# A change to a kernel

A Trainium2 kernel in Tile. Each change is traced through the code before it is run; then its result is given, and at the end why.

## The inputs

From the reference program:

~~~python
D_MODEL = 1024
BATCH = 1
SEQ = 256
DEPTH = 1
RET_HEADS = 4
RET_DV = D_MODEL // RET_HEADS
RET_DK = RET_DV // 2
RET_CHUNK = 128
SC_WIDTH = D_MODEL
CONV_WIDTH = 3
NSA_DH = 64
NSA_HEADS = D_MODEL // NSA_DH
NSA_KV_HEADS = 4
NSA_HPG = NSA_HEADS // NSA_KV_HEADS
CMP_BLOCK = 32
CMP_STRIDE = 16
CMP_HIDDEN = 256
SLC_BLOCK = 64
N_SELECT = 16
WINDOW = 512
Q_CHUNK = 64
D_FF = ((8 * D_MODEL // 3 + 127) // 128) * 128
N_BRANCH = 3
EPS = 1e-6
NEG = -1e30
FORCE = 1e6
RET_QK_W = RET_HEADS * RET_DK
RET_V_W = RET_HEADS * RET_DV
NSA_Q_W = NSA_HEADS * NSA_DH
NSA_KV_W = NSA_KV_HEADS * NSA_DH
IN_SPLITS = (RET_QK_W, RET_QK_W, RET_V_W, RET_V_W, SC_WIDTH, SC_WIDTH, SC_WIDTH,
             NSA_Q_W, 6 * NSA_KV_W, 3 * NSA_HEADS, N_BRANCH * D_MODEL)
IN_WIDTH = sum(IN_SPLITS)
IN_OFFSETS = tuple(np.cumsum(IN_SPLITS)[:-1].tolist())
kernel_name = 'hybrid_retention_shortconv_nsa_block'
_drawn_inputs = setup_inputs
def setup_inputs(seed: int = 0) -> dict:
    key = jax.random.key(seed)
    ks = jax.random.split(key, 17)
    nrm = jax.random.normal
    f32 = jnp.float32
    return {
        'x': nrm(ks[0], (BATCH, SEQ, D_MODEL), f32),
        'attn_norm_w': 1.0 + 0.02 * nrm(ks[1], (DEPTH, D_MODEL), f32),
        'w_in': nrm(ks[2], (DEPTH, D_MODEL, IN_WIDTH), f32) * D_MODEL ** -0.5,
        'ret_norm_w': 1.0 + 0.02 * nrm(ks[3], (DEPTH, RET_V_W), f32),
        'w_ret_out': nrm(ks[4], (DEPTH, RET_V_W, D_MODEL), f32) * RET_V_W ** -0.5,
        'sc_conv_w': nrm(ks[5], (DEPTH, CONV_WIDTH, SC_WIDTH), f32) * CONV_WIDTH ** -0.5,
        'w_sc_out': nrm(ks[6], (DEPTH, SC_WIDTH, D_MODEL), f32) * SC_WIDTH ** -0.5,
        'nsa_cmp_pos': 0.02 * nrm(ks[7], (DEPTH, 2, CMP_BLOCK, NSA_DH), f32),
        'nsa_cmp_w1': nrm(ks[8], (DEPTH, 2, CMP_BLOCK * NSA_DH, CMP_HIDDEN), f32) * (CMP_BLOCK * NSA_DH) ** -0.5,
        'nsa_cmp_w2': nrm(ks[9], (DEPTH, 2, CMP_HIDDEN, NSA_DH), f32) * CMP_HIDDEN ** -0.5,
        'w_nsa_out': nrm(ks[10], (DEPTH, NSA_Q_W, D_MODEL), f32) * NSA_Q_W ** -0.5,
        'w_mix_out': nrm(ks[11], (DEPTH, D_MODEL, D_MODEL), f32) * D_MODEL ** -0.5,
        'ffn_norm_w': 1.0 + 0.02 * nrm(ks[12], (DEPTH, D_MODEL), f32),
        'w_ffn_up': nrm(ks[13], (DEPTH, D_MODEL, 2 * D_FF), f32) * D_MODEL ** -0.5,
        'ffn_conv_w': nrm(ks[14], (DEPTH, CONV_WIDTH, 2 * D_FF), f32) * CONV_WIDTH ** -0.5,
        'w_ffn_down': nrm(ks[15], (DEPTH, D_FF, D_MODEL), f32) * D_FF ** -0.5,
        'final_norm_w': 1.0 + 0.02 * nrm(ks[16], (D_MODEL,), f32),
    }
def setup_inputs(seed=0):
    import zlib
    import numpy as np
    out = dict(_drawn_inputs(seed))
    spreads = {}
    factors = {'ret_norm_w': 8.0, 'nsa_cmp_pos': 39.574, 'ffn_norm_w': 4.457, 'final_norm_w': 8.161}
    for name, (base, spread) in spreads.items():
        noise = np.random.default_rng([zlib.crc32(name.encode()), seed]).standard_normal(out[name].shape)
        drawn = base * np.exp(spread * noise) if base else spread * noise
        out[name] = __import__('jax').numpy.asarray(drawn.astype(out[name].dtype))
    for name, factor in factors.items():
        out[name] = (out[name] * factor).astype(out[name].dtype)
    return out
~~~

## The kernel

This version passes the check below.

~~~python
import math
from contextlib import ExitStack
import numpy as np
import concourse.bass as bass
import concourse.tile as tile
from concourse import mybir
from concourse._compat import with_exitstack
from concourse.masks import make_identity
F32 = mybir.dt.float32
F32R = mybir.dt.float32r
AF = mybir.ActivationFunctionType
OP = mybir.AluOpType
AX = mybir.AxisListType
PSUM = bass.MemoryType.PSUM
S = 256
D = 1024
KB = 8
NEG = -1e30
BIG = 3.0e38
EPS = 1e-6
NF = 22
RQ, RK, RV, RG = 0, 512, 1024, 2048
SB, SC, SX, NQ = 3072, 4096, 5120, 6144
KC, VC, KS, VS, KW, VW = 7168, 7424, 7680, 7936, 8192, 8448
NG, MG = 8704, 8752
CV_ATT, CV_RET, CV_FFN, CV_SC, CV_FC, CV_POS, CV_W2K, CV_W2V = 0, 8, 16, 24, 48, 180, 212, 468
CV_N = 596
CM_Z, CM_T, CM_C0, CM_C1, CM_ANY, CM_BLK, CM_SEL = 0, 128, 384, 400, 416, 418, 422
CM_N = 486
def _schedule():
    p = []
    p += [("kc", 0), ("vc", 0), ("ks", 0), ("kw", 0)]
    p += [("w1", i) for i in range(4)]
    p += [("nq", g) for g in range(4)]
    p += [("scx", j) for j in range(8)] + [("sb", j) for j in range(4)]
    p += [("rq", i) for i in range(2)] + [("rk", i) for i in range(2)]
    p += [("rv", i) for i in range(4)] + [("rg", i) for i in range(4)]
    p += [("mg", i) for i in range(12)]
    p += [("o_sc", i) for i in range(4)] + [("o_nsa", i) for i in range(4)] + [("o_ret", i) for i in range(4)]
    p += [("mix", i) for i in range(4)]
    p += [("up", j) for j in range(NF)] + [("dn", j) for j in range(NF // 2)]
    return p
_ORDER = _schedule()
_INDEX = {k: i for i, k in enumerate(_ORDER)}
@with_exitstack
def kernel_body(
    ctx: ExitStack,
    tc: tile.TileContext,
    xT: bass.AP,
    xt: bass.AP,
    wp: bass.AP,
    wv: bass.AP,
    cv: bass.AP,
    fin: bass.AP,
    cm: bass.AP,
    rc: bass.AP,
    out: bass.AP,
):
    nc = tc.nc
    V, A, T, G = nc.vector, nc.scalar, nc.tensor, nc.gpsimd
    def f32(ap):
        return ap.bitcast(F32)
    def pool(name, **kw):
        return tc.tile_pool(name=name, bufs=1, reuse_waits="tile", **kw)
    keep = ctx.enter_context(pool("keep"))
    wpool = ctx.enter_context(pool("wpool"))
    psum = ctx.enter_context(tc.tile_pool(name="psum", bufs=1, space=PSUM))
    mix_es = ctx.enter_context(ExitStack())
    def bank(tag):
        t = psum.tile([128, 512], F32, tag=tag, name=f"ps_{tag}", bufs=3 if tag == "mm" else 5)
        return t
    ident = keep.tile([128, 128], F32, name="ident")
    cvt = keep.tile([128, CV_N], F32, name="cvt")
    cmt = keep.tile([128, CM_N], F32, name="cmt")
    mhalf = keep.tile([128, 2], F32, name="mhalf")
    rethalf = keep.tile([128, 8], F32, name="rethalf")
    RAWB, SPB = 4, 5
    def ring(p, nb):
        def get():
            return [p.tile([128, 1024], F32R, tag=n, name=n, bufs=nb) for n in ("whi", "wlo")]
        return [get] * nb
    splitters, count = ring(wpool, SPB), [0]
    class Item:
        def __init__(self, srcs, consume, pull=0):
            self.srcs, self.consume, self.pull = srcs, consume, pull
            self.raw, self.parts = [], []
        def load(self):
            for ap, n in self.srcs:
                r = wpool.tile([128, 1024], F32, tag="raw", name="raw", bufs=RAWB)
                nc.sync.dma_start(r[:, :n], ap)
                self.raw.append(r)
        def split(self):
            for (ap, n), r in zip(self.srcs, self.raw):
                hi, lo = splitters[count[0] % len(splitters)]()
                count[0] += 1
                A.copy(hi[:, :n], r[:, :n])
                V.tensor_sub(lo[:, :n], r[:, :n], f32(hi[:, :n]))
                self.parts.append((hi, lo))
    def halves(name, i):
        w = wp[_INDEX[(name, i)]]
        return [(w[:, 0:1024], 1024), (w[:, 1024:2048], 1024)]
    def then(it, f, before=False):
        old = it.consume
        def go(parts):
            if before:
                f()
            old(parts)
            if not before:
                f()
        it.consume = go
        return it
    def piece(name, i, consume, **kw):
        return Item(halves(name, i), consume, **kw)
    def mm(o, l, r, start, stop):
        T.matmul(o, l, r, start=start, stop=stop, skip_group_check=True)
    def mm3(o, l, r, start, stop):
        (lh, ll), (rh, rl) = l, r
        mm(o, lh, rh, start, False)
        mm(o, lh, rl, False, False)
        mm(o, ll, rh, False, stop)
    pending = []
    def later(f):
        pending.append(f)
    def stream(items, gen=None, la=2, ls=1):
        n = len(items)
        for i in range(-la, n):
            if 0 <= i + la < n and not items[i + la].raw:
                items[i + la].load()
            if 0 <= i + ls < n and not items[i + ls].parts:
                items[i + ls].split()
            if i < 0:
                continue
            due = pending[:]
            pending.clear()
            items[i].consume(items[i].parts)
            for f in due:
                f()
            for _ in range(items[i].pull):
                if gen is not None:
                    next(gen, None)
    def f_consume(act, evac, kmajor=False):
        def go(parts):
            ah, al = act() if callable(act) else act
            ps = bank("mm")
            order = [(b, k) for k in range(KB) for b in range(2)] if kmajor else [(b, k) for b in range(2) for k in range(KB)]
            for n, (b, k) in enumerate(order):
                hi, lo = parts[b]
                c = slice(k * 128, (k + 1) * 128)
                o = ps[:, b * 256 : (b + 1) * 256]
                start = n == 0 if kmajor else k == 0
                mm3(o, (hi[:, c], lo[:, c]), (ah[:, k, :], al[:, k, :]), start, k == KB - 1)
            evac(ps)
        return go
    def t_pair(name, i0, act, evac, **kw):
        ah, al = act
        st = {}
        def go(half):
            def run(parts):
                for t in range(2):
                    if half == 0:
                        st[t] = bank("mm")
                    for q, (hi, lo) in enumerate(parts):
                        for kk in range(2):
                            k = half * 4 + q * 2 + kk
                            c = slice(kk * 512, (kk + 1) * 512)
                            a = slice(t * 128, (t + 1) * 128)
                            mm3(st[t], (ah[:, k, a], al[:, k, a]), (hi[:, c], lo[:, c]), k == 0, k == KB - 1)
                    if half == 1:
                        evac(t, st[t])
            return run
        return [piece(name, i0, go(0), **kw), piece(name, i0 + 1, go(1), **kw)]
    yp = mix_es.enter_context(pool("yp"))
    hT = [yp.tile([128, KB, S], F32R, tag=n, name=n) for n in ("hTh", "hTl")]
    M = []
    rstd = yp.tile([128, S], F32, name="rstd")
    ones = yp.tile([128, 128], F32, name="ones")
    xT_s = yp.tile([128, KB, S], F32, tag="ysch", name="xT_s")
    xw = [yp.tile([128, KB, S], F32R, tag=n, name=n) for n in ("ynsah", "ynsal")]
    sq = yp.tile([128, KB, S], F32, tag="yscl", name="sq")
    attn_w = yp.tile([128, KB], F32, name="attn_w")
    nc.scalar.dma_start(attn_w, cv[:, CV_ATT : CV_ATT + KB])
    V.memset(mhalf, -0.5)
    warm = yp.tile([128, 2], F32, name="warm")
    A.activation(warm, mhalf, AF.Exp)
    V.memset(ones, 1.0)
    make_identity(nc, ident)
    def attw(k):
        return attn_w[:, k : k + 1]
    def head_load(c):
        nc.sync.dma_start(xT_s[:, 2 * c : 2 * c + 2, :], xT[:, 2 * c : 2 * c + 2, :])
    def head_chunk(c):
        for k in range(2 * c, 2 * c + 2):
            A.activation(xw[0][:, k, :], xT_s[:, k, :], AF.Copy, scale=attw(k))
            V.scalar_tensor_tensor(
                xw[1][:, k, :], xT_s[:, k, :], attw(k), f32(xw[0][:, k, :]), op0=OP.mult, op1=OP.subtract
            )
    def head_square(c):
        cs = slice(2 * c, 2 * c + 2)
        A.activation(sq[:, cs, :], xT_s[:, cs, :], AF.Square)
    def row_rstd(ps, rs):
        V.tensor_scalar(rs, ps, 1.0 / D, EPS, op0=OP.mult, op1=OP.add)
        G.tensor_tensor(rs, rs, mhalf, op=OP.pow)
    def spread(rs, tmp, dst):
        pb = bank("aux")
        for t in range(2):
            c = slice(t * 128, (t + 1) * 128)
            V.tensor_scalar(tmp[:, c], ident, rs[:, t : t + 1], None, op0=OP.mult)
            mm(pb[:, c], ones, tmp[:, c], True, True)
        V.tensor_copy(dst, pb[:, 0:S])
    rs0 = yp.tile([128, 2], F32, name="rs0")
    def head_rstd():
        ps = bank("aux")
        for t in range(2):
            for k in range(KB):
                mm(ps[:, t : t + 1], sq[:, k, t * 128 : (t + 1) * 128], ones[:, 0:1], k == 0, k == KB - 1)
        row_rstd(ps[:, 0:2], rs0)
        spread(rs0, sq[:, 1, :], rstd)
    def head_h():
        for k in range(KB):
            V.scalar_tensor_tensor(xT_s[:, k, :], xT_s[:, k, :], attw(k), rstd, op0=OP.mult, op1=OP.mult)
            if k % 2 == 1:
                c = slice(k - 1, k + 1)
                A.copy(hT[0][:, c, :], xT_s[:, c, :])
                V.tensor_sub(hT[1][:, c, :], xT_s[:, c, :], f32(hT[0][:, c, :]))
    att_es = ExitStack()
    at = att_es.enter_context(pool("at"))
    kd = [at.tile([128, 4, 528], F32R, name=n) for n in ("kdh", "kdl")]
    vz = at.tile([128, 2, 2, 4, 128], F32R, name="vz")
    vbd = at.tile([128, 4, 4, 128], F32R, name="vbd")
    sg = at.tile([128, 2, 48], F32, name="sg")
    KCOL = {("ks", 1): 0, ("ks", 0): 128, ("kw", 0): 272, ("kw", 1): 400}
    sc_tmp = att_es.enter_context(pool("sc_tmp"))
    cp_es = ExitStack()
    cp = cp_es.enter_context(pool("cp"))
    splitters += [lambda: (lambda z: (z[:, 0, :], z[:, 1, :]))(yp.tile([128, 2, 1024], F32R, tag="m", name="w_m"))]
    blk = {}
    def cmp_raw_evac(kv):
        def evac(ps):
            p4 = ps.rearrange("p (b t) -> p b t", b=2)
            d = cp.tile([128, 4, S], F32, tag="dd", name="dd", bufs=2)
            dv = d.rearrange("p (b two) t -> p b two t", two=2)
            for par in range(2):
                r = slice(par * 64, par * 64 + 64)
                V.tensor_tensor(dv[0:64, :, par, :], p4[r], rstd[r].unsqueeze(1).to_broadcast([64, 2, S]), op=OP.mult)
            nc.scalar.dma_start(d[64:128, :, 0 : S - 1], d[0:64, :, 1:S])
            bb = cp.tile([128, 16, 2, 4, 16], F32R, tag="bb", name="bb", bufs=2)
            G.memset(f32(bb), 0.0)
            pos = cvt[:, CV_POS + 16 * kv : CV_POS + 16 * kv + 16]
            A.copy(bb[:, :, 0, 0, 15], pos)
            V.tensor_sub(bb[:, :, 1, 0, 15], pos, f32(bb[:, :, 0, 0, 15]))
            d5 = d.rearrange("p g (c l two) -> p l g c two", two=2, l=8)
            for i in range(2):
                src = d5[:, :, :, i : i + 15, 0]
                hi, lo = (bb[:, 8 * i : 8 * i + 8, x, :, 0:15] for x in range(2))
                A.copy(hi, src)
                V.tensor_sub(lo, src, f32(hi))
            blk[kv] = bb.rearrange("p l s g c -> p l (s g c)")
        return evac
    def key_evac(name):
        def evac(ps):
            p4 = ps.rearrange("p (b t) -> p b t", b=2)
            for par in range(2):
                r = slice(par * 64, par * 64 + 64)
                o = slice(64 - par * 64, 128 - par * 64)
                kv4 = [k.rearrange("p (b two) t -> p b two t", two=2) for k in kd]
                for t in range(2):
                    c = KCOL[(name, t)]
                    src = p4[r, :, t * 128 : (t + 1) * 128]
                    dst = [k[r, :, par, c : c + 128] for k in kv4]
                    A.copy(dst[0], src)
                    V.tensor_sub(dst[1], src, f32(dst[0]))
                c = min(KCOL[(name, t)] for t in range(2))
                for k in kv4:
                    nc.gpsimd.dma_start(k[o, :, par, c : c + 256], k[r, :, par, c : c + 256])
        return evac
    hid = {}
    def w1_consume(kv, half):
        def go(parts):
            if half == 0:
                hid[kv] = bank("aux")
            ps = hid[kv][:, 0:256]
            for q, (hi, lo) in enumerate(parts):
                for l in range(4):
                    lp = half * 8 + q * 4 + l
                    c = slice(l * 256, (l + 1) * 256)
                    mm(ps, blk[kv][:, lp, :], hi[:, c], lp == 0, False)
                    mm(ps, blk[kv][:, lp, :], lo[:, c], False, lp == 15)
            if half == 1:
                compress_act(kv, ps)
        return go
    def compress_act(kv, ps):
        zr = cp.tile([128, 256], F32, tag="zr", name="zr", bufs=1)
        A.copy(zr, ps)
        later(lambda: compress_gelu(kv, zr))
    def compress_gelu(kv, zr):
        a = math.sqrt(2.0 / math.pi)
        pz = bank("aux")
        z = pz[0:64, 0:256]
        mm(z, cmt[:, CM_SEL : CM_SEL + 64], zr, True, True)
        s1 = cp.tile([64, 256], F32, tag="s1", name="s1", bufs=2)
        A.activation(s1, z, AF.Square)
        V.tensor_scalar(s1, s1, 0.044715, 1.0, op0=OP.mult, op1=OP.add)
        V.tensor_mul(s1, s1, z)
        A.activation(s1, s1, AF.Tanh, scale=a)
        V.scalar_tensor_tensor(s1, s1, 1.0, z, op0=OP.add, op1=OP.mult)
        later(lambda: compress_out(kv, s1))
    def compress_out(kv, th):
        pt = bank("aux")
        for n in range(2):
            T.transpose(pt[:, n * 64 : n * 64 + 64], th[:, n * 128 : (n + 1) * 128], ident[:64, :64])
        ht = cp.tile([128, 2, 64], F32, tag="ht", name="ht", bufs=2)
        A.mul(ht, pt[:, 0:128], 0.5)
        if kv == 0:
            later(lambda: compress_k(ht))
        else:
            hr = cp.tile([128, 2, 4, 8, 16], F32, tag="dd", name="hr", bufs=2)
            hv = ht.rearrange("p n (g o c) -> p n g o c", g=4, o=1)
            for n in range(2):
                V.tensor_copy(hr[:, n], hv[:, n].to_broadcast([128, 4, 8, 16]))
            later(lambda: compress_v(hr))
    def compress_k(ht):
        pk = bank("aux")
        for n in range(2):
            w = cvt[:, CV_W2K + 128 * n : CV_W2K + 128 * n + 128]
            mm(pk[:, 0:64], w, ht[:, n, :], n == 0, n == 1)
        pkv = pk[:, 0:64].rearrange("p (g c) -> p g c", g=4)
        A.copy(kd[0][:, :, 256:272], pkv)
        V.tensor_sub(kd[1][:, :, 256:272], pkv, f32(kd[0][:, :, 256:272]))
    def compress_v(hr):
        pv = bank("aux")
        for g in range(4):
            for n in range(2):
                w = cvt[:, CV_W2V + 64 * n : CV_W2V + 64 * n + 64]
                mm(pv[:, g * 64 : g * 64 + 64], hr[:, n, g].rearrange("p a b -> p (a b)"), w, n == 0, n == 1)
        vf = cp.tile([128, 4, 4, 64], F32, tag="dd", name="vf", bufs=2)
        pv3 = pv[:, 0:256].rearrange("p (g d) -> p g d", g=4)
        for q in range(4):
            V.tensor_scalar(vf[:, :, q, :], pv3, cmt[:, CM_BLK + q : CM_BLK + q + 1], None, op0=OP.mult)
        for g in range(4):
            A.copy(vbd[:, g, :, 0:64], vf[:, g])
            V.tensor_sub(vbd[:, g, :, 64:128], vf[:, g], f32(vbd[:, g, :, 0:64]))
    def vv_evac(t, br, ps):
        rs = rs0[:, t : t + 1]
        pv = ps[:, 0:256].rearrange("p (g d) -> p g d", g=4)
        hi, lo = vz[:, t, br, :, 0:64], vz[:, t, br, :, 64:128]
        A.activation(hi, pv, AF.Copy, scale=rs)
        V.scalar_tensor_tensor(lo, pv, rs, f32(hi), op0=OP.mult, op1=OP.subtract)
    def vv_items():
        st = {}
        def go(ks, off):
            def run(parts):
                if ks[0] == 0:
                    st["a"] = [bank("mm"), bank("mm")]
                    st["w"] = bank("mm")
                for k in ks:
                    hi, lo = parts[k - off]
                    for t in range(2):
                        a = slice(t * 128, (t + 1) * 128)
                        l = (xw[0][:, k, a], xw[1][:, k, a])
                        mm3(st["a"][t][:, 0:304], l, (hi[:, 0:304], lo[:, 0:304]), k == 0, k == 7)
                        mm3(
                            st["w"][:, t * 256 : t * 256 + 256],
                            l,
                            (hi[:, 304:560], lo[:, 304:560]),
                            k == 0 and t == 0,
                            k == 7,
                        )
                if ks[-1] == 7:
                    for t in range(2):
                        vv_evac(t, 0, st["a"][t])
                        A.activation(sg[:, t, :], st["a"][t][:, 256:304], AF.Tanh, scale=rsh[:, t : t + 1])
                        V.tensor_scalar(sg[:, t, :], sg[:, t, :], 1.0, 0.5, op0=OP.add, op1=OP.mult)
                    for t in range(2):
                        vv_evac(t, 1, st["w"][:, t * 256 : t * 256 + 256])
                    cg = sg[:, 0, :].rearrange("p (h b) -> p h b", b=3)[:, :, 0:1]
                    V.tensor_scalar(cg, cg, cmt[:, CM_ANY : CM_ANY + 1], None, op0=OP.mult)
            return run
        res = []
        for ks in ([0], [1], [2, 3], [4, 5], [6, 7]):
            res.append(Item([(wv[:, j, :], 560) for j in ks], go(ks, ks[0])))
        return res
    aw_es = ExitStack()
    qs_t = {}
    sc_prod = {}
    def q_evac(g):
        def evac(ps):
            p4 = ps.rearrange("p (b t) -> p b t", b=2)
            qs = at.tile([128, 2, 2, S], F32R, tag="qs", name="qs", bufs=2)
            for par in range(2):
                r = slice(par * 64, par * 64 + 64)
                o = slice((1 - par) * 64, (1 - par) * 64 + 64)
                A.mul(qs[r, par], p4[r], 0.125)
                V.scalar_tensor_tensor(qs[o, par], p4[r], 0.125, f32(qs[r, par]), op0=OP.mult, op1=OP.subtract)
            qs_t[g] = qs
        return evac
    def soft_step(u, t, pr):
        g, par = u["g"], u["par"]
        tt = slice(t * 128, (t + 1) * 128)
        lw = qs_t[g][:, par, pr, tt]
        p = aw.tile([128, 528 if t else 272], F32, tag=f"P{t}", name=f"P{t}", bufs=4)
        st = aw.tile([128, 3], F32, tag="st", name="st", bufs=6)
        sm = aw.tile([128, 3], F32, tag="sm", name="sm", bufs=6)
        gv = sg.rearrange("p t (g a b r) -> p t g b a r", g=4, a=2, b=2)
        u["P"][(t, pr)] = p
        if t == 0:
            b0 = bank("aux")
            mm(b0[:, 0:272], lw, kd[0][:, g, 128:400], True, False)
            mm(b0[:, 0:272], lw, kd[1][:, g, 128:400], False, True)
            regs = [
                (0, b0[:, 128:144], 128, 16, CM_C0),
                (1, b0[:, 0:128], 0, 128, CM_T),
                (2, b0[:, 144:272], 144, 128, CM_T),
            ]
        else:
            b0, b1 = bank("aux"), bank("aux")
            mm(b0[:, 0:272], lw, kd[0][:, g, 0:272], True, False)
            mm(b0[:, 0:272], lw, kd[1][:, g, 0:272], False, True)
            mm(b1[:, 0:256], lw, kd[0][:, g, 272:528], True, False)
            mm(b1[:, 0:256], lw, kd[1][:, g, 272:528], False, True)
            regs = [
                (0, b0[:, 256:272], 256, 16, CM_C1),
                (1, b0[:, 0:256], 0, 256, CM_T),
                (2, b1[:, 0:256], 272, 256, CM_Z),
            ]
        for r, src, c, n, mk in regs:
            V.tensor_tensor_reduce(
                p[:, c : c + n], src, cmt[:, mk : mk + n], -1.0, BIG, OP.add, OP.min, st[:, r : r + 1]
            )
        for r, src, c, n, mk in regs:
            pp = p[:, c : c + n]
            A.activation(pp, pp, AF.Exp, bias=st[:, r : r + 1], scale=-1.0, accum_out=sm[:, r : r + 1])
        V.reciprocal(sm, sm)
        V.tensor_mul(sm, sm, gv[:, t, g, par, pr, :])
        for r, src, c, n, mk in regs:
            pp, cf = p[:, c : c + n], sm[:, r : r + 1]
            if r == 0:
                h = par + 2 * pr
                o = u["pc"][:, t].rearrange("p (s h c) -> p s h c", s=2, h=4)[:, :, h, :]
                A.activation(o, pp.unsqueeze(1).to_broadcast([128, 2, 16]), AF.Copy, scale=cf)
            elif r == 1:
                A.activation(pp, pp, AF.Copy, scale=cf)
            else:
                V.tensor_scalar(pp, pp, cf, None, op0=OP.mult)
    JOBS = [
        [(0, pr, t, (0 if t == 0 else 128), pr * 256 + t * 128) for pr in range(2) for t in range(2)],
        [(1, pr, t, (144 if t == 0 else 272), pr * 256 + t * 128) for pr in range(2) for t in range(2)],
        [(br, pr, 1, (0 if br == 0 else 400), br * 256 + pr * 128) for br in range(2) for pr in range(2)],
    ]
    def pt_step(u, j):
        pt = bank("aux")
        for br, pr, t, c, dst in JOBS[j]:
            T.transpose(pt[:, dst : dst + 128], u["P"][(t, pr)][:, c : c + 128], ident)
        ph = aw.tile([128, 512], F32R, tag="ph", name="ph", bufs=2)
        pl = aw.tile([128, 512], F32R, tag="pl", name="pl", bufs=2)
        A.copy(ph, pt)
        V.tensor_sub(pl, pt, f32(ph))
        u[j] = (ph, pl)
    def av_step(u, j):
        g = u["g"]
        ph, pl = u.pop(j)
        if j == 0:
            u["og"] = bank("aux")
        og = u["og"]
        if j < 2:
            mm(og, vz[:, 0, j, g, :], ph, j == 0, False)
            mm(og, vz[:, 0, j, g, :], pl, False, False)
        else:
            o = og.rearrange("p (b t) -> p b t", b=2)[:, :, 128:256]
            for br in range(2):
                c = slice(br * 256, br * 256 + 256)
                for x in (ph, pl):
                    mm(o, vz[:, 1, br, g, :], x[:, c].rearrange("p (b t) -> p b t", b=2), False, False)
    def pc_step(u):
        if u["pcT"] is None:
            return
        pt = bank("aux")
        for t in range(2):
            T.transpose(pt[:, t * 128 : (t + 1) * 128], u["pc"][:, t, :], ident)
        ch = u["pcT"]
        A.copy(ch, pt[:, 0:S])
        V.tensor_sub(ch[64:128], pt[64:128, 0:S], f32(ch[64:128]))
    def out_step(u):
        g, par, og = u["g"], u["par"], u["og"]
        og3 = og.rearrange("p (b t) -> p b t", b=2)
        for pr in range(2):
            mm(og3[:, pr, :], vbd[:, g, par + 2 * pr, :], u["pcT"], False, pr == 1)
        low = aw.tile([64, 2, S], F32, tag="low", name="low", bufs=1)
        A.copy(low, og3[64:128])
        V.tensor_add(u["y"][par * 64 : par * 64 + 64], og3[0:64], low)
        if par == 1:
            cs = slice(2 * g, 2 * g + 2)
            A.copy(ynsa[0][:, cs, :], u["y"])
            V.tensor_sub(ynsa[1][:, cs, :], u["y"], f32(ynsa[0][:, cs, :]))
    def attention():
        units = []
        for g in range(4):
            for par in range(2):
                units.append({"g": g, "par": par, "P": {}})
        cur = {}
        for i in range(len(units) + 1):
            u = units[i] if i < len(units) else None
            v = units[i - 1] if i else None
            if u is not None:
                if u["par"] == 0:
                    cur["pc"] = aw.tile([128, 2, 128], F32, tag="pc", name="pc", bufs=2)
                    V.memset(cur["pc"], 0.0)
                    cur["y"] = aw.tile([128, 2, S], F32, tag="y", name="y", bufs=2)
                u["y"] = cur["y"]
                u["pc"] = cur["pc"]
            for k in range(4):
                if u is not None:
                    soft_step(u, k // 2, k % 2)
                if v is not None:
                    if k < 3:
                        pt_step(v, k)
                    if k == 0:
                        v["pcT"] = aw.tile([128, S], F32R, tag="ch", name="ch", bufs=2)
                        pc_step(v)
                    if k:
                        av_step(v, k - 1)
                    if k == 3:
                        out_step(v)
                yield
    def conv3(z, w, o, first_on_act=True):
        A.activation(o, z, AF.Copy, scale=w[2])
        V.scalar_tensor_tensor(o[:, 1:S], z[:, 0 : S - 1], w[1], o[:, 1:S], op0=OP.mult, op1=OP.add)
        V.scalar_tensor_tensor(o[:, 2:S], z[:, 0 : S - 2], w[0], o[:, 2:S], op0=OP.mult, op1=OP.add)
    def scx_evac(j):
        def evac(ps):
            sx = sc_tmp.tile([128, S], F32, tag="sx", name="sx", bufs=1)
            A.copy(sx, ps[:, S : 2 * S])
            V.tensor_mul(sx, ps[:, 0:S], sx)
            u = sc_tmp.tile([128, S], F32, tag="u", name="u", bufs=3)
            conv3(sx, [cvt[:, CV_SC + 8 * i + j : CV_SC + 8 * i + j + 1] for i in range(3)], u)
            sc_prod[j] = u
        return evac
    def sb_evac(i):
        def evac(ps):
            for b in range(2):
                j = 2 * i + b
                u = sc_prod[j]
                V.tensor_mul(u, ps[:, b * S : (b + 1) * S], u)
                A.copy(ysc[0][:, j, :], u)
                V.tensor_sub(ysc[1][:, j, :], u, f32(ysc[0][:, j, :]))
        return evac
    rsh = at.tile([128, 2], F32, name="rsh")
    def scx(j, **kw):
        return piece("scx", j, f_consume(hT, scx_evac(j)), **kw)
    def sbp(j, **kw):
        return piece("sb", j, f_consume(hT, sb_evac(j)), **kw)
    def nqp(g, **kw):
        return piece("nq", g, f_consume(hT, q_evac(g)), **kw)
    def head_rest():
        head_rstd()
        V.tensor_scalar(rsh, rs0, 0.5, None, op0=OP.mult)
    vv = vv_items()
    items = vv + [
        piece("kc", 0, f_consume(xw, cmp_raw_evac(0))),
        then(piece("vc", 0, f_consume(xw, cmp_raw_evac(1))), head_h, before=True),
        piece("ks", 0, f_consume(hT, key_evac("ks"))),
        piece("w1", 0, w1_consume(0, 0)),
        piece("kw", 0, f_consume(hT, key_evac("kw"))),
        piece("w1", 1, w1_consume(0, 1)),
        nqp(0),
        piece("w1", 2, w1_consume(1, 0)),
        scx(0),
        piece("w1", 3, w1_consume(1, 1)),
        scx(1),
    ]
    then(vv[1], head_rest)
    head_load(0)
    vv[0].load()
    head_load(1)
    vv[1].load()
    head_load(2)
    head_load(3)
    nc.sync.dma_start(cvt, cv)
    nc.sync.dma_start(cmt, cm)
    head_chunk(0)
    vv[0].split()
    head_chunk(1)
    vv[1].split()
    for c in range(2, 4):
        head_chunk(c)
    for c in range(4):
        head_square(c)
    V.tensor_scalar(rethalf, cvt[:, CV_RET : CV_RET + 8], 0.5, None, op0=OP.mult)
    stream(items)
    ynsa = [yp.tile([128, KB, S], F32R, tag=n, name=n) for n in ("ynsah", "ynsal")]
    ysc = [yp.tile([128, KB, S], F32R, tag=n, name=n) for n in ("ysch", "yscl")]
    stream([sbp(0), scx(2)])
    assert not pending
    splitters.pop()
    cp_es.close()
    aw = aw_es.enter_context(pool("aw"))
    thg = {}
    def mg_evac(key):
        def evac(ps):
            th = yp.tile([128, 512], F32, tag="thg", name="thg", bufs=6)
            A.activation(th, ps, AF.Tanh, scale=0.5)
            thg[key] = th
        return evac
    def o_evac(key):
        n, j = key
        def evac(ps):
            th = thg[key]
            if not M:
                M.append(yp.tile([128, KB, S], F32, tag="m", name="m"))
            d = M[0][:, 2 * j : 2 * j + 2, :].rearrange("p b t -> p (b t)")
            if n == "o_sc":
                V.scalar_tensor_tensor(d, th, 1.0, ps, op0=OP.add, op1=OP.mult)
                return
            V.scalar_tensor_tensor(th, th, 1.0, ps, op0=OP.add, op1=OP.mult)
            V.tensor_add(d, d, th)
            if n == "o_ret":
                hi, lo = (z[:, 2 * j : 2 * j + 2, :].rearrange("p b t -> p (b t)") for z in mT)
                A.mul(hi, d, 0.5)
                V.scalar_tensor_tensor(lo, d, 0.5, f32(hi), op0=OP.mult, op1=OP.subtract)
        return evac
    GATE = {"o_ret": 0, "o_sc": 1, "o_nsa": 2}
    YY = {"o_sc": ysc, "o_nsa": ynsa}
    def mgp(n, j, **kw):
        return piece("mg", GATE[n] * 4 + j, f_consume(hT, mg_evac((n, j))), **kw)
    def op(n, j, **kw):
        return piece(n, j, f_consume(YY[n], o_evac((n, j))), **kw)
    att = attention()
    items = []
    plan = [("q", 1, 2), ("x", 3, 2), ("b", 1, 1), ("x", 4, 2), ("x", 5, 1), ("q", 2, 2)]
    plan += [("b", 2, 1), ("x", 6, 2), ("x", 7, 1), ("q", 3, 2), ("b", 3, 1)]
    for kind, i, p in plan:
        items.append({"x": scx, "b": sbp, "q": nqp}[kind](i, pull=p))
    for j in range(4):
        items += [mgp("o_sc", j, pull=2), op("o_sc", j, pull=1)]
    for j in range(4):
        items += [mgp("o_nsa", j, pull=2)]
    stream(items, att)
    for _ in att:
        pass
    aw_es.close()
    att_es.close()
    b_es = ExitStack()
    bp = b_es.enter_context(pool("bp"))
    yret = [bp.tile([128, KB, S], F32R, tag=n, name=n) for n in ("yreth", "yretl")]
    YY["o_ret"] = yret
    r_es = ExitStack()
    rp = r_es.enter_context(pool("rp"))
    rct = rp.tile([128, 1536], F32, name="rct")
    nc.scalar.dma_start(rct, rc)
    qk = {n: [rp.tile([128, 4, S], F32R, name=f"{n}{x}") for x in "hl"] for n in ("q", "k")}
    rv = [rp.tile([128, 2, D], F32R, name=f"rv{x}") for x in "hl"]
    gg = {(t, c): rp.tile([128, 512], F32, name=f"gg{t}{c}") for t in range(2) for c in range(2)}
    def rope_evac(n, i):
        def evac(ps):
            p3 = ps.rearrange("p (h t) -> p h t", h=2)
            C = rct[:, 0:S].unsqueeze(1)
            Sn = rct[:, S : 2 * S].unsqueeze(1)
            t1 = rp.tile([128, 2, S], F32, tag="t1", name="t1", bufs=2)
            t2 = rp.tile([128, 2, S], F32, tag="t2", name="t2", bufs=1)
            V.tensor_tensor(t1, p3, C.to_broadcast([128, 2, S]), op=OP.mult)
            for a in range(2):
                o, r = slice(64 * a, 64 * a + 64), slice(64 - 64 * a, 128 - 64 * a)
                V.tensor_tensor(t2[o], p3[r], Sn[o].to_broadcast([64, 2, S]), op=OP.mult)
            V.tensor_add(t1, t1, t2)
            hi, lo = (z[:, 2 * i : 2 * i + 2, :] for z in qk[n])
            A.copy(hi, t1)
            V.tensor_sub(lo, t1, f32(hi))
        return evac
    def rv_evac(c):
        def evac(t, ps):
            hi, lo = (z[:, t, c * 512 : (c + 1) * 512] for z in rv)
            A.copy(hi, ps)
            V.tensor_sub(lo, ps, f32(hi))
        return evac
    def rg_evac(c):
        def evac(t, ps):
            g = gg[(t, c)]
            A.activation(g, ps, AF.Tanh, scale=0.5)
            V.scalar_tensor_tensor(g, g, 1.0, ps, op0=OP.add, op1=OP.mult)
        return evac
    def ret_scores(u):
        h = u["h"]
        (qh, ql), (kh, kl) = [[z[:, h, :] for z in qk[n]] for n in ("q", "k")]
        ps = bank("aux")
        for kt in range(2):
            ks = slice(kt * 128, (kt + 1) * 128)
            o = ps[:, 0:256] if kt == 0 else ps[:, 256:384]
            q = slice(kt * 128, 256)
            mm3(o, (kh[:, ks], kl[:, ks]), (qh[:, q], ql[:, q]), True, True)
        s = rp.tile([128, 384], F32, tag="s", name="s", bufs=1)
        sh = rp.tile([128, 384], F32R, tag="sh", name="sh", bufs=2)
        sl = rp.tile([128, 384], F32R, tag="sl", name="sl", bufs=2)
        dc = rct[:, 512 + 256 * h : 512 + 256 * (h + 1)]
        V.tensor_mul(s[:, 0:256], ps[:, 0:256], dc)
        V.tensor_mul(s[:, 256:384], ps[:, 256:384], dc[:, 0:128])
        A.copy(sh, s)
        V.tensor_sub(sl, s, f32(sh))
        u["s"] = (sh, sl)
    def ret_values(u):
        h = u["h"]
        sh, sl = u["s"]
        vs_ = slice(h * 256, (h + 1) * 256)
        po = bank("aux")
        for t in range(2):
            o = po[:, t * 256 : (t + 1) * 256]
            for kt in range(t + 1):
                c = slice(t * 128, t * 128 + 128) if kt == 0 else slice(256, 384)
                mm3(o, (sh[:, c], sl[:, c]), (rv[0][:, kt, vs_], rv[1][:, kt, vs_]), kt == 0, kt == t)
        bs = rp.tile([128, 2, 6], F32, tag="bs", name="bs", bufs=2)
        mv = rp.tile([128, 2, 2], F32, tag="mv", name="mv", bufs=2)
        rs = rp.tile([128, 2], F32, tag="rs2", name="rs2", bufs=2)
        for t in range(2):
            V.bn_stats(bs[:, t, :], po[:, t * 256 : (t + 1) * 256])
            V.bn_aggr(mv[:, t, :], bs[:, t, :])
        V.tensor_scalar(rs, mv[:, :, 1], EPS, None, op0=OP.add)
        G.tensor_tensor(rs, rs, mhalf, op=OP.pow)
        for t in range(2):
            gt = gg[(t, h // 2)][:, (h % 2) * 256 : (h % 2) * 256 + 256]
            V.scalar_tensor_tensor(
                gt, po[:, t * 256 : (t + 1) * 256], mv[:, t, 0:1], gt, op0=OP.subtract, op1=OP.mult
            )
            A.activation(gt, gt, AF.Copy, scale=rs[:, t : t + 1])
    def ret_out(u):
        h = u["h"]
        pt = bank("aux")
        for t in range(2):
            gt = gg[(t, h // 2)][:, (h % 2) * 256 : (h % 2) * 256 + 256]
            for b in range(2):
                T.transpose(pt[:, b * 256 + t * 128 : b * 256 + t * 128 + 128], gt[:, b * 128 : b * 128 + 128], ident)
        for b in range(2):
            kk = 2 * h + b
            src = pt[:, b * 256 : b * 256 + 256]
            w = rethalf[:, kk : kk + 1]
            A.activation(yret[0][:, kk, :], src, AF.Copy, scale=w)
            V.scalar_tensor_tensor(yret[1][:, kk, :], src, w, f32(yret[0][:, kk, :]), op0=OP.mult, op1=OP.subtract)
    def retention():
        us = [{"h": h} for h in range(4)]
        for i in range(6):
            if i < 4:
                ret_scores(us[i])
            if 1 <= i < 5:
                ret_values(us[i - 1])
            if i >= 2:
                ret_out(us[i - 2])
            yield
    items = [piece("r" + n, i, f_consume(hT, rope_evac(n, i))) for n in "qk" for i in range(2)]
    for c in range(2):
        items += t_pair("rv", 2 * c, hT, rv_evac(c))
    items += t_pair("rg", 0, hT, rg_evac(0))
    p1 = dict(pull=1)
    items += t_pair("rg", 2, hT, rg_evac(1), **p1)
    for j in range(4):
        items += [op("o_nsa", j, **p1)]
    ret = retention()
    stream(items, ret)
    for _ in ret:
        pass
    r_es.close()
    mp = b_es.enter_context(pool("mp"))
    wpool2 = b_es.enter_context(pool("wpool2"))
    splitters += ring(wpool2, 3)
    mT = [yp.tile([128, KB, S], F32R, tag=n, name="mT") for n in ("ysch", "yscl")]
    x2T = mp.tile([128, KB, S], F32, name="x2T")
    nc.scalar.dma_start(x2T, xT)
    x2w = [yp.tile([128, KB, S], F32R, tag=n, name="x2w") for n in ("ynsah", "ynsal")]
    ps_q = []
    sq2 = []
    def half_stat(t, c):
        cc = slice(c * 512, c * 512 + 512)
        q = mp.tile([128, 2], F32, tag=f"ssq{c}", name="ssq", bufs=2)
        A.activation(hn[t][:, cc], x2[t][:, cc], AF.Square, accum_out=q[:, 0:1])
        if c == 0:
            V.tensor_scalar(q[:, 1:2], q[:, 0:1], 1.0 / D, EPS, op0=OP.mult, op1=OP.add)
            ssq[t] = q
        else:
            V.scalar_tensor_tensor(q[:, 1:2], q[:, 0:1], 1.0 / D, ssq[t][:, 1:2], op0=OP.mult, op1=OP.add)
            rs = mp.tile([128, 1], F32, tag="rs", name="rs", bufs=2)
            G.tensor_tensor(rs, q[:, 1:2], mhalf[:, 0:1], op=OP.pow)
            ssq[t] = rs
    ssq = {}
    def ffw(k):
        return cvt[:, CV_FFN + k : CV_FFN + k + 1]
    def mix_evac(j):
        def evac(ps):
            if j == 0:
                ps_q.append(bank("aux"))
                sq2.append(yp.tile([128, KB, S], F32, tag="m", name="sq2"))
            for k in (2 * j, 2 * j + 1):
                c = slice((k % 2) * S, (k % 2) * S + S)
                V.tensor_add(x2T[:, k, :], ps[:, c], x2T[:, k, :])
                A.activation(x2w[0][:, k, :], x2T[:, k, :], AF.Copy, scale=ffw(k))
                V.scalar_tensor_tensor(x2w[1][:, k, :], x2T[:, k, :], ffw(k), f32(x2w[0][:, k, :]), op0=OP.mult, op1=OP.subtract)
            ks = slice(2 * j, 2 * j + 2)
            A.activation(sq2[0][:, ks, :], x2T[:, ks, :], AF.Square)
            V.tensor_add(sq2[0][:, 2 * j, :], sq2[0][:, 2 * j, :], sq2[0][:, 2 * j + 1, :])
            if j:
                V.tensor_add(sq2[0][:, 0, :], sq2[0][:, 0, :], sq2[0][:, 2 * j, :])
        return evac
    def mix_sums():
        for t in range(2):
            mm(ps_q[0][:, t : t + 1], sq2[0][:, 0, t * 128 : (t + 1) * 128], ones[:, 0:1], True, True)
        row_rstd(ps_q[0][:, 0:2], rs0)
        spread(rs0, sq2[0][:, 1, :], rstd)
    items = []
    for j in range(4):
        items += [mgp("o_ret", j), op("o_ret", j)]
    items += [piece("mix", j, f_consume(mT, mix_evac(j), kmajor=j == 0)) for j in range(4)]
    fp = b_es.enter_context(pool("fp"))
    h2 = []
    finb = fp.tile([128, D], F32, name="finb")
    nc.scalar.dma_start(finb, fin.to_broadcast([128, D]))
    x2, hn = [], []
    NX = 4
    def ffn_h():
        h2.extend(yp.tile([128, KB, S], F32R, tag=n, name="h2") for n in ("hTh", "hTl"))
        for c in range(4):
            hf = fp.tile([128, 2, S], F32, tag="hf", name="hf", bufs=1)
            ks = slice(2 * c, 2 * c + 2)
            for b in range(2):
                k = 2 * c + b
                V.scalar_tensor_tensor(hf[:, b, :], x2T[:, k, :], ffw(k), rstd, op0=OP.mult, op1=OP.mult)
            A.copy(h2[0][:, ks, :], hf)
            V.tensor_sub(h2[1][:, ks, :], hf, f32(h2[0][:, ks, :]))
    def token_major():
        x2b = bp.tile([128, 2, D], F32, tag="yreth", name="x2b")
        hnb = bp.tile([128, 2, D], F32, tag="yretl", name="hnb")
        x2.extend(x2b[:, t, :] for t in range(2))
        hn.extend(hnb[:, t, :] for t in range(2))
        for t in range(2):
            for c in range(2):
                pt = bank("mm")
                for b in range(4):
                    T.transpose(pt[:, b * 128 : (b + 1) * 128], x2T[:, 4 * c + b, t * 128 : (t + 1) * 128], ident)
                A.copy(x2[t][:, c * 512 : (c + 1) * 512], pt)
    acts = {}
    def up_evac(j):
        def evac(ps):
            if j == 0:
                mix_sums()
            if j % 2 == 0:
                acts[j // 2] = [fp.tile([128, 2, S], F32R, tag=f"act{x}", name=f"act{x}", bufs=3) for x in "hl"]
            u = fp.tile([128, 2, S], F32, tag="uu", name="uu", bufs=3)
            if j < NX:
                z = fp.tile([128, 2, S], F32, tag="zz", name="zz", bufs=1)
                zf = z.rearrange("p b t -> p (b t)")
                V.tensor_tensor(z, ps.rearrange("p (b t) -> p b t", b=2), rstd.unsqueeze(1).to_broadcast([128, 2, S]), op=OP.mult)
                ps = zf
            for b in range(2):
                ch = j + NF * b
                conv3(
                    ps[:, b * S : (b + 1) * S],
                    [cvt[:, CV_FC + 44 * i + ch : CV_FC + 44 * i + ch + 1] for i in range(3)],
                    u[:, b, :],
                )
            A.activation(u[:, 0, :], u[:, 0, :], AF.Silu)
            V.tensor_mul(u[:, 0, :], u[:, 0, :], u[:, 1, :])
            hi, lo = (z[:, j % 2, :] for z in acts[j // 2])
            A.copy(hi, u[:, 0, :])
            V.tensor_sub(lo, u[:, 0, :], f32(hi))
        return evac
    pd = {}
    def dn_consume(i):
        def go(parts):
            ah, al = acts[i]
            last = i == NF // 2 - 1
            for t in range(2):
                a = slice(t * 128, (t + 1) * 128)
                for c in range(2):
                    if i == 0:
                        pd[(t, c)] = bank("aux")
                    w = slice(c * 512, (c + 1) * 512)
                    for kk, (hi, lo) in enumerate(parts):
                        mm3(
                            pd[(t, c)],
                            (ah[:, kk, a], al[:, kk, a]),
                            (hi[:, w], lo[:, w]),
                            i == 0 and kk == 0,
                            last and kk == 1,
                        )
                    if last:
                        V.tensor_add(x2[t][:, w], pd[(t, c)], x2[t][:, w])
                        half_stat(t, c)
                        V.tensor_mul(x2[t][:, w], x2[t][:, w], finb[:, w])
            if last:
                for t in range(2):
                    finish(t)
        return go
    def finish(t):
        rs = ssq[t]
        c0, c1 = slice(0, 512), slice(512, 1024)
        A.activation(hn[t][:, c0], x2[t][:, c0], AF.Copy, scale=rs)
        nc.sync.dma_start(out[:, t, c0], hn[t][:, c0])
        V.tensor_scalar(hn[t][:, c1], x2[t][:, c1], rs, None, op0=OP.mult)
        nc.scalar.dma_start(out[:, t, c1], hn[t][:, c1])
    for j in range(NF):
        act = x2w if j < NX else lambda: h2
        it = piece("up", j, f_consume(act, up_evac(j), kmajor=j == 0))
        if j == NX - 1:
            then(it, ffn_h, before=True)
        if j == NF - 4:
            then(it, token_major)
        items.append(it)
        if j % 2 == 1 and j >= 3:
            items.append(piece("dn", j // 2 - 1, dn_consume(j // 2 - 1)))
    items.append(piece("dn", NF // 2 - 1, dn_consume(NF // 2 - 1)))
    stream(items)
    b_es.close()
def _consts():
    p = np.arange(128)
    cm = np.zeros((128, CM_N), np.float32)
    cm[:, CM_T : CM_T + 128] = np.where(p[None, :] <= p[:, None], 0.0, NEG)
    c = np.arange(16)
    for t, o in ((0, CM_C0), (1, CM_C1)):
        tok = p[:, None] + 128 * t
        cm[:, o : o + 16] = np.where((16 * c[None, :] + 31 <= tok) & (c[None, :] < 15), 0.0, NEG)
    cm[:, CM_ANY] = p >= 31
    h = (p // 16) % 4
    for q in range(4):
        cm[:, CM_BLK + q] = h == q
    j = np.arange(64)
    cm[:, CM_SEL : CM_SEL + 64] = (p[:, None] % 64 == j[None, :]) * 1.0 + (p[:, None] % 64 == 15) * 1.0
    rc = np.zeros((128, 1536), np.float32)
    theta = 10000.0 ** (-np.linspace(0.0, 1.0, 64, dtype=np.float32))
    pos = np.arange(S).astype(np.float32)
    ang = (pos[None, :] * np.tile(theta, 2).astype(np.float32)[:, None]).astype(np.float32)
    rc[:, 0:S] = np.cos(ang)
    rc[:, S : 2 * S] = np.where(p[:, None] < 64, -1.0, 1.0) * np.sin(ang)
    for hh in range(4):
        lg = np.log1p(-(2.0 ** (-5.0 - hh)))
        rel = np.arange(256)[None, :] - p[:, None]
        rc[:, 512 + 256 * hh : 512 + 256 * (hh + 1)] = np.where(rel >= 0, np.exp(lg * np.maximum(rel, 0)), 0.0) * 128.0**-0.5
    return cm, rc
def _pack(w):
    w_in = w["w_in"][0]
    def fm(src, *cols):
        b = np.stack([src[:, c : c + 128].reshape(KB, 128, 128) for c in cols])
        return b.transpose(2, 0, 1, 3).reshape(128, 2048)
    def tm(src, col, half):
        return src[half * 512 : half * 512 + 512, col : col + 512].reshape(4, 128, 512).transpose(1, 0, 2).reshape(128, 2048)
    single = {"kc": KC, "vc": VC, "ks": KS, "kw": KW}
    tcol = {"rv": RV, "rg": RG}
    fcol = {"rq": RQ, "rk": RK, "nq": NQ, "sb": SB, "mg": MG}
    outs = {"o_sc": "w_sc_out", "o_nsa": "w_nsa_out", "o_ret": "w_ret_out", "mix": "w_mix_out"}
    w1 = w["nsa_cmp_w1"][0].reshape(2, 2, 8, 128, 256)
    up, dn = w["w_ffn_up"][0], w["w_ffn_down"][0]
    wp = np.empty((len(_ORDER), 128, 2048), np.float32)
    for n, (name, i) in enumerate(_ORDER):
        if name in single:
            a = fm(w_in, single[name], single[name] + 128)
        elif name in fcol:
            a = fm(w_in, fcol[name] + 256 * i, fcol[name] + 256 * i + 128)
        elif name == "scx":
            a = fm(w_in, SC + 128 * i, SX + 128 * i)
        elif name == "w1":
            a = w1[i // 2, i % 2].transpose(1, 0, 2).reshape(128, 2048)
        elif name in tcol:
            a = tm(w_in, tcol[name] + 512 * (i // 2), i % 2)
        elif name in outs:
            a = fm(w[outs[name]][0], 256 * i, 256 * i + 128)
        elif name == "up":
            a = fm(up, 128 * i, NF * 128 + 128 * i)
        else:
            a = dn[256 * i : 256 * i + 256].reshape(2, 128, D).transpose(1, 0, 2).reshape(128, 2048)
        wp[n] = a
    wv = np.concatenate([w_in[:, VS : VS + 256], w_in[:, NG : NG + 48], w_in[:, VW : VW + 256]], 1)
    wv = wv.reshape(KB, 128, 560).transpose(1, 0, 2)
    def pk(v):
        return v.reshape(-1, 128).T
    pos = w["nsa_cmp_pos"][0].reshape(2, 16, 2, 64).transpose(2, 3, 0, 1).reshape(128, 32)
    w2 = w["nsa_cmp_w2"][0].reshape(2, 2, 128, 64)
    w2k = np.concatenate([w2[0], w2[0]], -1).transpose(1, 0, 2).reshape(128, 256)
    w2v = w2[1].transpose(1, 0, 2).reshape(128, 128)
    cv = np.concatenate(
        [
            pk(w["attn_norm_w"][0]),
            pk(w["ret_norm_w"][0]),
            pk(w["ffn_norm_w"][0]),
            pk(w["sc_conv_w"][0]),
            pk(w["ffn_conv_w"][0]),
            pos,
            w2k,
            w2v,
        ],
        1,
    )
    x = w["x"][0]
    xT = x.T.reshape(KB, 128, S).transpose(1, 0, 2)
    xt = x.reshape(2, 128, D).transpose(1, 0, 2)
    cm, rc = _consts()
    return {"xT": xT, "xt": xt, "wp": wp, "wv": wv, "cv": cv, "fin": w["final_norm_w"].reshape(1, D), "cm": cm, "rc": rc}
def kernel(**inputs):
    import concourse.bacc as _bacc
    import concourse.tile as _tile
    from concourse import mybir as _mybir
    from concourse.bass_utils import run_bass_kernel_spmd as _run
    nc = _bacc.Bacc("TRN2", target_bir_lowering=False, num_devices=1)
    arrays, args = {}, []
    for name, a in _pack({k: np.asarray(v) for k, v in inputs.items()}).items():
        a = np.ascontiguousarray(a)
        arrays[f"in_{name}_dram"] = a
        args.append(nc.dram_tensor(f"in_{name}_dram", a.shape, _mybir.dt.from_np(a.dtype), kind="ExternalInput").ap())
    args.append(nc.dram_tensor("out_0_dram", (128, 2, D), F32, kind="ExternalOutput").ap())
    with _tile.TileContext(nc) as tc:
        kernel_body(tc, *args)
    r = _run(nc, [arrays], core_ids=[0])
    got = r.results[0]["out_0_dram"]
    return np.ascontiguousarray(np.asarray(got).transpose(1, 0, 2).reshape(1, S, D))
~~~

## The check

Each version is built for the chip and then run in the instruction-level simulator with its race detector on. The run must end, and the outputs must be finite and agree with the reference within bounds. A version can fail by a data race, a semaphore race, a deadlock, NaN or inf, wrong values, a read of memory that it has not written, or a refusal by the build. The simulator fills memory that was never written with NaN and refuses most reads of bytes that still belong to an earlier tile. Tile gives a tile its slot at its first write; tiles of one tag take their slots in the order in which the code first writes them, while other ready work may be reordered; a deadlock over slots is found when the kernel is built.

## Change 1, to the kernel above

~~~diff
--- before.py
+++ after.py
@@ -75,6 +75,7 @@
     mhalf = keep.tile([128, 2], F32, name="mhalf")
     rethalf = keep.tile([128, 8], F32, name="rethalf")
     RAWB, SPB = 4, 5
+    WARM = 8
     def ring(p, nb):
         def get():
             return [p.tile([128, 1024], F32R, tag=n, name=n, bufs=nb) for n in ("whi", "wlo")]
@@ -179,10 +180,13 @@
     sq = yp.tile([128, KB, S], F32, tag="yscl", name="sq")
     attn_w = yp.tile([128, KB], F32, name="attn_w")
     nc.scalar.dma_start(attn_w, cv[:, CV_ATT : CV_ATT + KB])
+    V.memset(ones, 1.0)
     V.memset(mhalf, -0.5)
     warm = yp.tile([128, 2], F32, name="warm")
     A.activation(warm, mhalf, AF.Exp)
-    V.memset(ones, 1.0)
+    pw = bank("aux")
+    for _ in range(WARM):
+        mm(pw[:, 0:128], ones, ones, True, True)
     make_identity(nc, ident)
     def attw(k):
         return attn_w[:, k : k + 1]
@@ -567,15 +571,16 @@
         piece("w1", 3, w1_consume(1, 1)),
         scx(1),
     ]
-    then(vv[1], head_rest)
+    then(vv[2], head_rest)
     head_load(0)
     vv[0].load()
     head_load(1)
     vv[1].load()
     head_load(2)
     head_load(3)
-    nc.sync.dma_start(cvt, cv)
-    nc.sync.dma_start(cmt, cm)
+    vv[2].load()
+    nc.scalar.dma_start(cvt, cv)
+    nc.scalar.dma_start(cmt, cm)
     head_chunk(0)
     vv[0].split()
     head_chunk(1)
~~~

### Trace

1. The diff, hunk by hunk.
 - `WARM = 8`: a Python constant.
 - `V.memset(ones, 1.0)` moves ahead of the memset of `mhalf`; `pw = bank("aux")` takes one PSUM tile of tag "aux" (5 slots), and eight matmuls write `pw[:, 0:128]` from `ones`, fp32 128×128.
 - `head_rest` moves from the consume of `vv[1]` to that of `vv[2]`. It touches `sq`, `rs0`, `rstd`, `rsh` and two "aux" banks.
 - `vv[2].load()` is issued before `stream`: two "raw" tiles (4 slots).
 - The loads of `cvt` and `cmt` move from the sync queue to the scalar queue.

2. Warm matmuls: are operands written and legal? `V.memset(ones, 1.0)` precedes them, and `ones` is F32 [128,128], both stationary and moving. Each `mm` passes start True and stop True, so each overwrites; output is 128 fp32 columns, 512 bytes of one bank. The same tile is already used as an fp32 stationary operand in `mm(pb[:, c], ones, tmp[:, c], True, True)`. Closed by the memset line.

3. Does `pw`, never read, hold a slot? Its release depends on its accessors, which are eight TensorE writes that wait only on the memset. Bank order for "aux" becomes `pw`, then `ps` of `head_rstd`, then `pb` of `spread`, then `hid[0]`, and so on. The sixth "aux" tile waits for `pw`, whose last access ends early. Repeated writes to the same bytes come from one engine, whose matmuls complete in program order by the Trainium skill's TensorE page. No cycle closes here.

4. Does the shift by one slot matter later? Allocation is by tag and release, not by fixed parity. The long holders are `og`, `hid`, `ps_q` and the four `pd`; `pw` is released before all of them, so the number held at once is unchanged. At the end four `pd` plus no other "aux" tile remain after `mix_sums`. Closed.

5. The raw ring, RAWB = 4. Items: `vv[0]` one raw, `vv[1]` one, `vv[2]` two. Preloads now take 1 + 1 + 2 = 4 tiles, exactly the ring. Then splits of `vv[0]` and `vv[1]` read the first two. In `stream`, i = -2 sees `items[0].raw` filled; i = -1 sees `items[1].raw`, and `items[0].parts` filled; i = 0: `items[2].raw` is filled, so the load is skipped; `items[1].parts` exists. i = 1 loads `vv[3]` (tiles 5 and 6, on the slots of `vv[0]` and `vv[1]`, already split) and splits `vv[2]`. i = 2 loads `vv[4]` (tiles 7, 8, after `vv[2]`'s split), splits `vv[3]`. The order of first writes matches the order of item use. No load waits on a later one.

6. Split ring, SPB = 5, with `splitters` having five entries plus the appended "m" entry, six in rotation. Counts: `vv[0]` 1, `vv[1]` 2, `vv[2]` 3 and 4, unchanged by the diff, since no split moved. Closed.

7. `head_rest` after `vv[2]`: is `rstd` or `rs0` read earlier? At i = 2, `items[2].consume` runs the matmuls for k = 2, 3, then `head_rest`. `vv_evac` reads `rs0`, and the sigmoid reads `rsh`, only when `ks[-1] == 7`, in `vv[4]`. `rstd` is first read in `cmp_raw_evac` at item 5 and by `head_h` ahead of item 6. All are later in code than the write. Closed.

8. `then` captures `old = it.consume`; `vv[2]` is an `Item`, with no other wrapper. PSUM "mm" has three tiles open in `vv`; `head_rstd` uses "aux", so no fourth "mm" is asked for. Tile sees `sq` written by `head_square` before the stream and `tmp` writes `sq[:, 1, :]` after the sum matmuls read it. This WAR is tracked as before.

9. `cvt` and `cmt` on the scalar queue: does anything read them sooner? First read is `rethalf` from `cvt[:, CV_RET...]`, written in code after the DMA. The ACT queue also carries A instructions; the DMA reads an input and first-writes its own tile, so no data or slot wait can block ACT on a later instruction. HWDGE serves SP and ACT alike. The descriptor count is one run per row, far below 65,535.

10. Is the warm `A.activation(warm, mhalf, AF.Exp)` still fed? `V.memset(mhalf, -0.5)` stays ahead of it. `make_identity` writes `ident`, which the warm matmuls do not read. Closed.

11. Space: no new SBUF tile, and PSUM stays 3 + 5 = 8 banks.

12. Nothing found fails. The riskiest new access is the early load of `vv[2]`, filling all four raw slots; it closes with `vv[0].split()` and `vv[1].split()` freeing two before `vv[3]` loads. The unread `pw` closes through its release after its own matmuls. The forecast is that the version passes.

Verdict before the run: it passes the check (chance of passing: 93 in 100).

### Result

The version passed the check.

## Why change 1 passed

A near version read memory that it had not written, or went out of bounds:

~~~text
RuntimeError: Attempt to read data for sbuf tensor ones_75 (id: 14) accessed memory that's uninitialized
~~~

From that version to this one:

~~~diff
--- before.py
+++ after.py
@@ -181,4 +181,5 @@
     attn_w = yp.tile([128, KB], F32, name="attn_w")
     nc.scalar.dma_start(attn_w, cv[:, CV_ATT : CV_ATT + KB])
+    V.memset(ones, 1.0)
     V.memset(mhalf, -0.5)
     warm = yp.tile([128, 2], F32, name="warm")
@@ -187,5 +188,4 @@
     for _ in range(WARM):
         mm(pw[:, 0:128], ones, ones, True, True)
-    V.memset(ones, 1.0)
     make_identity(nc, ident)
     def attw(k):
~~~

Tile tracks dependencies through each tile's access history in the order the code issues accesses, so a read can wait only on a write that stands before it in the text. The place that could most easily have broken is the warm loop, `mm(pw[:, 0:128], ones, ones, True, True)`, now the first reader of `ones`. Here `V.memset(ones, 1.0)` stands above it, so the matmuls wait for the memset.

The near version kept the memset below the loop. There the memset is only a later write that must wait for the reads, and the matmuls read bytes nobody had written. The message names `ones_75` as uninitialized sbuf; the reader is not named, but the warm matmuls are the only accesses to `ones` ahead of the memset, and every other reader stands below it. Before the change the late memset was harmless, because the first reader of `ones` was `head_rstd`, run inside `stream`.

The other new accesses hold by the code. `vv[2].load()` brings the raw tiles to 1 + 1 + 2 = 4 = `RAWB`, and the splits of `vv[0]` and `vv[1]` release two before `vv[3]` loads two. `head_rest` after `vv[2]` still precedes `vv_evac` in `vv[4]` and `rstd` in `cmp_raw_evac`. The deciding rule comes from the code order and the message; the Trainium skill does not state it.

On a chip. No chip run of this version is shown, and a pass in the simulator leaves that open.

The trace in hindsight. The forecast was right. Step 2 decided it: "`V.memset(ones, 1.0)` precedes them" is exactly the order that the near version lacked. The recounts agree: four raw tiles, six splitters, five "aux" slots, three "mm" tiles open, eight banks. Step 12 ranked the raw ring as riskiest, whereas the near run shows the order around `ones` was the live risk; step 2 had already closed it. The pass settles for the simulator the doubts about the unread `pw` and the moved `cvt` and `cmt` loads. No step rested on a left-out line.

To carry over. When warm-up work is added ahead of a kernel's first real use of a constant tile, check that the tile's memset stands above the new reads in the code, since Tile orders a read only after writes issued earlier.
